# A change to a kernel

A Trainium2 kernel in raw Bass. Each change is traced through the code before it is run; then its result is given, and at the end why.

## The inputs

From the reference program:

~~~python
D_MODEL = 1024
BATCH = 1
SEQ = 1024
DEPTH = 1
HEAD_DIM = 64
FOX_HEADS = 8
FOX_WIDTH = FOX_HEADS * HEAD_DIM
MLSTM_HEADS = 8
MLSTM_QK_DIM = 32
MLSTM_V_DIM = 64
MLSTM_QK_WIDTH = MLSTM_HEADS * MLSTM_QK_DIM
MLSTM_V_WIDTH = MLSTM_HEADS * MLSTM_V_DIM
MIX_WIDTH = FOX_WIDTH + MLSTM_V_WIDTH
CONV_WIDTH = 4
FOX_BLOCK = 128
MLSTM_CHUNK = 64
SPLIT_WIDTHS = (FOX_WIDTH, FOX_WIDTH, FOX_WIDTH, FOX_HEADS,
                MLSTM_QK_WIDTH, MLSTM_QK_WIDTH, MLSTM_V_WIDTH,
                MLSTM_HEADS, MLSTM_HEADS, MLSTM_V_WIDTH)
IN_PROJ_WIDTH = sum(SPLIT_WIDTHS)
N_EXPERTS = 32
TOP_K = 4
D_EXPERT = D_MODEL
SWIGLU_ALPHA = 1.702
SWIGLU_LIMIT = 7.0
MOE_BLOCK = 128
NORM_EPS = 1e-5
kernel_name = "hymba_fox_mlstm_moe_layer"
_drawn_inputs = setup_inputs
def setup_inputs(seed: int = 0) -> dict:
    key = jax.random.key(seed)
    ks = jax.random.split(key, 20)
    n = jax.random.normal
    L = DEPTH
    return {
        "x": n(ks[0], (BATCH, SEQ, D_MODEL), jnp.float32),
        "attn_norm_w": 1.0 + 0.02 * n(ks[1], (L, D_MODEL), jnp.float32),
        "w_in": n(ks[2], (L, D_MODEL, IN_PROJ_WIDTH), jnp.float32) * D_MODEL ** -0.5,
        "fox_f_bias": 3.0 + 0.5 * n(ks[3], (L, FOX_HEADS), jnp.float32),
        "fox_q_norm_w": 1.0 + 0.02 * n(ks[4], (L, HEAD_DIM), jnp.float32),
        "fox_k_norm_w": 1.0 + 0.02 * n(ks[5], (L, HEAD_DIM), jnp.float32),
        "fox_out_norm_w": 1.0 + 0.02 * n(ks[6], (L, FOX_WIDTH), jnp.float32),
        "mlstm_conv_w": 0.5 * n(ks[7], (L, CONV_WIDTH, 2 * MLSTM_QK_WIDTH), jnp.float32),
        "mlstm_i_bias": 0.1 * n(ks[8], (L, MLSTM_HEADS), jnp.float32),
        "mlstm_f_bias": 3.0 + 0.5 * n(ks[9], (L, MLSTM_HEADS), jnp.float32),
        "mlstm_out_norm_w": 1.0 + 0.02 * n(ks[10], (L, MLSTM_V_WIDTH), jnp.float32),
        "w_out": n(ks[11], (L, MIX_WIDTH, D_MODEL), jnp.float32) * MIX_WIDTH ** -0.5,
        "moe_norm_w": 1.0 + 0.02 * n(ks[12], (L, D_MODEL), jnp.float32),
        "router_w": n(ks[13], (L, D_MODEL, N_EXPERTS), jnp.float32) * D_MODEL ** -0.5,
        "router_b": 0.01 * n(ks[14], (L, N_EXPERTS), jnp.float32),
        "expert_w_gate_up": n(ks[15], (L, N_EXPERTS, D_MODEL, 2 * D_EXPERT), jnp.float32) * D_MODEL ** -0.5,
        "expert_b_gate_up": 0.01 * n(ks[16], (L, N_EXPERTS, 2 * D_EXPERT), jnp.float32),
        "expert_w_down": n(ks[17], (L, N_EXPERTS, D_EXPERT, D_MODEL), jnp.float32) * D_EXPERT ** -0.5,
        "expert_b_down": 0.01 * n(ks[18], (L, N_EXPERTS, D_MODEL), jnp.float32),
    }
def setup_inputs(seed=0):
    import zlib
    import numpy as np
    out = dict(_drawn_inputs(seed))
    spreads = {}
    factors = {'mlstm_i_bias': 8.0, 'expert_b_gate_up': 8.0, 'expert_b_down': 8.0}
    for name, (base, spread) in spreads.items():
        noise = np.random.default_rng([zlib.crc32(name.encode()), seed]).standard_normal(out[name].shape)
        drawn = base * np.exp(spread * noise) if base else spread * noise
        out[name] = __import__('jax').numpy.asarray(drawn.astype(out[name].dtype))
    for name, factor in factors.items():
        out[name] = (out[name] * factor).astype(out[name].dtype)
    return out
~~~

## The kernel

This version passes the check below. Parts that the changes do not touch are left out, as marked.

~~~python
import math
import concourse.bass as bass
from concourse import mybir
P = 128
D = 1024
S = 1024
TT = S // P
KT = D // P
H = 8
HD = 64
QK = 32
AUG = HD + 2
SC = 2 * HD
VA = HD + 1
NE = 32
TOPK = 4
CH = 512
W_IN = 3096
EPS = 1e-5
ALPHA = 1.702
LIMIT = 7.0
NEG = -1e30
UN = 64
NW = 3 * UN
# ... lines 25 to 27 left out
NCH = 6
GU = 4
HC = CH // 2
C_FQ, C_FK, C_FV, C_FF, C_MQ, C_MV, C_MI, C_MF, C_MO = 0, 512, 1024, 1536, 1544, 2056, 2568, 2576, 2584
def layer_kernel(nc, A, out):
# ... lines 33 to 40 left out
    A_E = A_RAW + 48 * KB
# ... lines 42 to 44 left out
        def take(self, name, shape, dt=f32):
            n = 4
            for d in shape[1:]:
                n *= d
            t = nc.alloc_sbuf_tensor_at(name, shape, dt, offset=self.at)
            self.at += (n + 63) // 64 * 64
            assert self.at <= self.end, name
            return t
# ... lines 53 to 59 left out
    left = nc.sbuf_usable_end - A_E
    ext = Region(A_E, left)
    ident = ext.take("ident", [P, P])
    ones = ext.take("ones", [P, P])
    before = ext.take("before", [P, P])
# ... lines 65 to 95 left out
    bank_pairs = [nc.alloc_psum_tensor(f"banks{2 * i}_{2 * i + 1}", [P, 2 * CH], f32) for i in range(4)]
    ps = [bank_pairs[i // 2][:, (i % 2) * CH:(i % 2 + 1) * CH] for i in range(8)]
    def pair(i, n):
        return bank_pairs[i][:, 0:n]
# ... lines 100 to 126 left out
    def mm3(pe, o, lh, ll, rh, rl, start, stop):
        pe.matmul(o, lh, rh, start=start, stop=False)
        pe.matmul(o, lh, rl, start=False, stop=False)
        return pe.matmul(o, ll, rh, start=False, stop=stop)
# ... lines 131 to 153 left out
    def stage1():
        s_x = [sem("s1_x0"), sem("s1_x1")]
# ... lines 156 to 434 left out
    def stage2():
# ... lines 436 to 444 left out
        with nc.Block() as block:
# ... lines 446 to 496 left out
            def _(act):
# ... lines 498 to 500 left out
                def spread(t):
                    if t >= 2:
                        act.wait_ge(s_S, t - 1)
                    for h in range(H):
                        rows = slice(32 * (h % 4), 32 * (h % 4) + 32)
# ... lines 506 to 528 left out
            def _(dve):
# ... lines 530 to 563 left out
                for t in range(TT):
# ... lines 565 to 586 left out
                    for h in range(H):
                        j, g = h % 4, h // 4
                        rows, cols = slice(32 * j, 32 * j + 32), slice(j * VA, (j + 1) * VA)
# ... lines 590 to 692 left out
    def stage3():
# ... lines 694 to 701 left out
        with nc.Block() as block:
# ... lines 703 to 724 left out
            def _(pool):
# ... lines 726 to 742 left out
                def scale(t):
# ... lines 744 to 762 left out
            def _(act):
                act.activation(cneg[0:H], R[0:H], ACT.Copy, scale=-1.0).then_inc(s_cneg, 1)
                def turned(kind, i, g):
# ... lines 766 to 768 left out
                    if kind == "p":
# ... lines 770 to 773 left out
                        act.activation(PTS[:, slot % 4, 0, 0:w], b[:, 0:w * P].rearrange("p (j c) -> p j c", c=P), ACT.Copy).then_inc(s_hi, 1)
                    elif kind == "k":
                        act.activation(KA[:, 4 * g:4 * g + 4, tok(i)], b[:].rearrange("p (h c) -> p h c", h=4), ACT.Copy).then_inc(s_hi, 1)
                    else:
                        act.activation(QA[:, i % 2, 4 * g:4 * g + 4], b[:].rearrange("p (h c) -> p h c", h=4), ACT.Copy).then_inc(s_hi, 1)
                def values_hi(t):
                    act.wait_ge(s_vl[t % 2], 16 * (t // 2 + 1))
                    act.activation(VHL[:, t, :, 0], vraw[:, t % 2].rearrange("p (h d) -> p h d", h=H), ACT.Copy).then_inc(s_vhi, 1)
# ... lines 782 to 807 left out
            def _(dve):
                dve.tensor_copy(QB[HD:HD + 32].rearrange("p a h c -> p (a h c)"), bc(ones[HD:HD + 32, 0:1], [32, 2 * H * P])).then_inc(s_one, 1)
                dve.wait_ge(s_cneg, 1)
                dve.scalar_tensor_tensor(out=cneg2[0:H], in0=R[0:H], scalar=-1.0, in1=cneg[0:H].bitcast(f32), op0=ALU.mult, op1=ALU.subtract).then_inc(s_cneg, 1)
                def turned(kind, i, g):
# ... lines 813 to 815 left out
                    if kind == "p":
                        w = len(blocks_of(i // H, g))
                        at = PTS[:, PT_OF[kind, i, g] % 4]
                        dve.tensor_tensor(at[:, 1, 0:w], b[:, 0:w * P].rearrange("p (j c) -> p j c", c=P), at[:, 0, 0:w].bitcast(f32), ALU.subtract).then_inc(s_lo, 1)
                    elif kind == "k":
                        dve.tensor_tensor(KB_[0:HD, 4 * g:4 * g + 4, tok(i)], b[0:HD].rearrange("p (h c) -> p h c", h=4),
                                          KA[0:HD, 4 * g:4 * g + 4, tok(i)].bitcast(f32), ALU.subtract).then_inc(s_lo, 1)
                    else:
                        at = QA[HD:P, i % 2, 4 * g:4 * g + 4]
                        dve.tensor_tensor(at, b[HD:P].rearrange("p (h c) -> p h c", h=4), at.bitcast(f32), ALU.subtract).then_inc(s_lo, 1)
                def values_lo(t):
                    dve.wait_ge(s_vhi, t + 1)
                    dve.tensor_tensor(VHL[:, t, :, 1], vraw[:, t % 2].rearrange("p (h d) -> p h d", h=H), VHL[:, t, :, 0].bitcast(f32), ALU.subtract).then_inc(s_vlo, 1)
# ... lines 829 to 835 left out
                def outputs(t, g):
                    dve.wait_ge(s_pv, PT_OF["p", t * H + 4 * g + 3, t // 4] + 1)
                    dve.tensor_reduce(MIX[:, t, 4 * g * HD:(4 * g + 4) * HD].rearrange("p (h d) -> p h d", h=4),
                                      ps[6 + g].rearrange("p (h a d) -> p h d a", h=4, a=2), X, ALU.add).then_inc(s_o, 1)
# ... lines 840 to 845 left out
                def squares(t):
# ... lines 847 to 849 left out
                    dve.tensor_reduce(fsum[:, t % 2], osq[:].rearrange("p (h c) -> p h c", h=H), X, ALU.add).then_inc(s_fsum, 1)
# ... lines 851 to 964 left out
    def stage4():
# ... lines 966 to 968 left out
        s_wb, s_rw, s_x, s_st = s4("wb"), s4("rw"), [s4("x0"), s4("x1")], [s4("st0"), s4("st1")]
# ... lines 970 to 972 left out
        with nc.Block() as block:
            @block.sync
            def _(sp):
# ... lines 976 to 981 left out
                for t in range(TT + 1):
                    if t < TT:
                        if t >= 2:
                            sp.wait_ge(s_x1, t - 1)
                        sp.dma_start(xr[:, t % 2], x2[tok(t), :]).then_inc(s_x[t % 2], 16)
                    if t >= 1:
                        sp.wait_ge(s_x1, t)
                        sp.dma_start(dX1[tok(t - 1), :], x1[:, (t - 1) % 2]).then_inc(s_st[(t - 1) % 2], 16)
                        sp.wait_ge(s_h2, t)
                        sp.dma_start(dH2[tok(t - 1), :], h2[:, (t - 1) % 2]).then_inc(s_sh[(t - 1) % 2], 16)
                for i in range(2):
                    sp.wait_ge(s_st[i], 16 * TT // 2)
# ... lines 994 to 1002 left out
            def _(act):
                def mixed_hi(t):
# ... lines 1005 to 1007 left out
                    act.activation(XT[:, t % 2, 0].rearrange("p k c -> p (k c)"), pair(3, D), ACT.Copy).then_inc(s_mhi, 1)
                mixed_hi(0)
                for c in range(2):
                    for q in range(4):
                        act.wait_ge(s_raw[c][q], 16)
                        act.activation(WH[:, c, 2 * q:2 * q + 2], WRAW[:, c, 2 * q:2 * q + 2], ACT.Copy).then_inc(s_hi, 1)
                for t in range(TT + 1):
                    if t + 1 < TT:
                        mixed_hi(t + 1)
                    if t >= 1:
# ... lines 1018 to 1020 left out
                        act.activation(h2T[:].rearrange("p k c -> p (k c)"), pair(2, D), ACT.Copy).then_inc(s_h2T, 1)
# ... lines 1022 to 1027 left out
            def _(dve):
                def mixed_lo(t):
                    dve.wait_ge(s_mhi, t + 1)
                    dve.tensor_tensor(XT[:, t % 2, 1].rearrange("p k c -> p (k c)"), pair(3, D), XT[:, t % 2, 0].bitcast(f32).rearrange("p k c -> p (k c)"), ALU.subtract).then_inc(s_mlo, 1)
                mixed_lo(0)
                for c in range(2):
                    for q in range(4):
                        dve.wait_ge(s_hi, 4 * c + q + 1)
                        ks = slice(2 * q, 2 * q + 2)
                        dve.tensor_tensor(WL[:, c, ks], WRAW[:, c, ks], WH[:, c, ks].bitcast(f32), ALU.subtract).then_inc(s_w, 1)
                dve.wait_ge(s_wb, 16)
                dve.wait_ge(s_rw, 32)
                for t in range(TT):
# ... lines 1041 to 1043 left out
                    dve.wait_ge(s_x[t % 2], 16 * (t // 2 + 1))
                    if t >= 2:
                        dve.wait_ge(s_st[t % 2], 16 * (t // 2))
                        dve.wait_ge(s_ss, t - 1)
                    dve.tensor_tensor(x1[:, t % 2], xr[:, t % 2], pair(t % 2, D), ALU.add).then_inc(s_x1, 1)
# ... lines 1049 to 1054 left out
                    if t >= 1:
                        dve.wait_ge(s_l, t)
                        dve.tensor_tensor(logits[:, t - 1], ps[4][:, 0:NE], rb[:], ALU.add).then_inc(s_lg, 1)
                dve.wait_ge(s_l, TT)
                dve.tensor_tensor(logits[:, TT - 1], ps[4][:, 0:NE], rb[:], ALU.add).then_inc(s_lg, 1)
# ... lines 1060 to 1110 left out
    be = r5.take("be", [P, NE])
# ... lines 1112 to 1128 left out
    def stage5():
# ... lines 1130 to 1134 left out
        with nc.Block() as block:
            @block.sync
            def _(sp):
                sp.wait_ge(s_z, 1)
                sp.dma_start(dTok.rearrange("(s p) a -> s (p a)", p=UN), zrow[0:SBMAX + 2]).then_inc(s_zd, 16)
# ... lines 1140 to 1155 left out
                for i in range(2):
                    sp.dma_start(tokr[0:SBMAX, i * UN:(i + 1) * UN], units[i:i + SBMAX]).then_inc(s_tk, 16)
# ... lines 1158 to 1179 left out
            def _(dve):
# ... lines 1181 to 1184 left out
                dve.tensor_tensor(g4[:], m8[:, :, 0:TOPK], bc(m8[:, :, 0:1], [P, TT, TOPK]), ALU.subtract).then_inc(s_m, 1)
# ... lines 1186 to 1188 left out
                dve.tensor_reduce(selS[:], sel[:].rearrange("p (t k) e -> p t e k", k=TOPK), X, ALU.add).then_inc(s_sel, 1)
# ... lines 1190 to 1199 left out
                link(dve.tensor_tensor_scan(be[:], onesE[:], nb[:], 0.0, ALU.mult, ALU.add))
                link(dve.tensor_tensor(bs[:], be[:], nb[:], ALU.subtract))
                link(dve.scalar_tensor_tensor(out=rank[:], in0=bc(bs[:].unsqueeze(1), [P, TT, NE]), scalar=float(UN), in1=ps[0][:, 0:TT * NE].rearrange("p (t e) -> p t e", e=NE), op0=ALU.mult, op1=ALU.add))
                link(dve.tensor_tensor(rank[:], rank[:], tsum[:, 0:TT], ALU.add))
# ... lines 1204 to 1206 left out
                link(dve.tensor_reduce(posf[:], prod[:], X, ALU.add))
                dve.tensor_copy(pos[:], posf[:]).then_inc(s_pos, 1)
                link(dve.tensor_scalar(ns[:], nb[:], 0.0, None, ALU.is_gt))
                for j in range(3, S // UN, 3):
                    link(dve.scalar_tensor_tensor(out=ns[:], in0=nb[:], scalar=float(j), in1=ns[:], op0=ALU.is_gt, op1=ALU.add))
                link(dve.tensor_tensor_scan(se[:], onesE[:], ns[:], 0.0, ALU.mult, ALU.add))
                link(dve.tensor_scalar(le[:], se[:], srow[:, 0:1], None, ALU.is_le))
                link(dve.tensor_reduce(entf[:, 0:1], le[:], X, ALU.add))
                link(dve.tensor_scalar(entf[:, 0:1], entf[:, 0:1], float(NE - 1), None, ALU.min))
                link(dve.tensor_scalar(hot[:], iotaE[:], entf[:, 0:1], None, ALU.is_equal))
                link(dve.tensor_tensor(ns[:], ns[:], se[:], ALU.subtract))
                link(dve.scalar_tensor_tensor(out=ns[:], in0=ns[:], scalar=3.0, in1=bs[:], op0=ALU.mult, op1=ALU.add))
                link(dve.scalar_tensor_tensor(out=ns[:], in0=srow[:, 0:1].broadcast_to([P, NE]), scalar=3.0, in1=ns[:], op0=ALU.mult, op1=ALU.add))
                link(dve.tensor_tensor(ns[:], ns[:], hot[:], ALU.mult))
                link(dve.tensor_reduce(entf[:, 1:2], ns[:], X, ALU.add))
                link(dve.tensor_tensor(hot[:], be[:], hot[:], ALU.mult))
                link(dve.tensor_reduce(entf[:, 3:4], hot[:], X, ALU.add))
                link(dve.tensor_tensor(entf[:, 2:3], entf[:, 3:4], entf[:, 1:2], ALU.subtract))
# ... lines 1225 to 1228 left out
                dve.tensor_scalar(diag[:], ident[:, 0:SSB + 1], entf[:, 0:1], None, ALU.mult).then_inc(s_diag, 1)
                link(dve.memset(rowkey[:], -1.0))
                for g in range(4):
                    dve.tensor_scalar(rowkey[32 * g:32 * g + NE, g // 2:g // 2 + 1], srow[32 * g:32 * g + NE], -32.0 * g, None, ALU.add)
                dve.wait_ge(s_braw, 16 * 12)
                up = braw[0:64].rearrange("p (j g n) -> p j g n", j=3, g=2)[:, :, 1]
                dve.tensor_scalar(up, up, 1.0, None, ALU.add).then_inc(s_bt, 1)
                up = braw[64:128, HC:CH]
                dve.tensor_scalar(up, up, 1.0, None, ALU.add).then_inc(s_bt, 1)
                dve.wait_ge(s_bt, 2)
                dve.tensor_copy(btab[:], braw[:]).then_inc(s_bt, 1)
                dve.wait_ge(s_bt, 3)
                for at in (32, 96):
                    rows = slice(at, at + NE)
                    dve.tensor_tensor(btab[rows], braw[rows], btab[rows].bitcast(f32), ALU.subtract)
# ... lines 1244 to 1249 left out
                link(dve.tensor_reduce(gsum[:], g4[:], X, ALU.add))
# ... lines 1251 to 1260 left out
            def _(pe):
# ... lines 1262 to 1268 left out
                for g in range(2):
                    for i in range(2 * GU):
                        c, j = i // 2, i % 2
                        rows, at = slice(64 * (c // 3), 64 * (c // 3) + NE), (c % 3) * CH + g * HC + j * P
                        q, n = c // 3, 6 - 4 * (c // 3)
                        last = pe.transpose(ps[4 + q][:, (g * n + i % 6) * NE:(g * n + i % 6 + 1) * NE], braw[rows, at:at + P], ident[rows, rows])
                last.then_inc(s_bT, 1)
                pe.wait_ge(s_tk, 32)
                pe.transpose(ps[2][:, 0:SBMAX], tokr[0:SBMAX], ident[0:SBMAX, 0:SBMAX]).then_inc(s_tT, 1)
    w_gu = A["expert_w_gate_up"][0].rearrange("e (k p) n -> e p k n", p=P)
    w_dn = A["expert_w_down"][0].rearrange("e (k p) n -> e p k n", p=P)
    b_gu, b_dn = A["expert_b_gate_up"][0], A["expert_b_down"][0]
# ... lines 1281 to 1288 stand in the diff
    r6e = Region(ext.at, nc.sbuf_usable_end - ext.at)
    yb = r6e.take("yb", [P, 2, CH])
    btab = r6e.take("btab", [P, 3 * CH], f32r)
    hot_e = r6e.take("hot_e", [P, 2, P], f32r)
    r6t = Region(A_TR, 4 * KB)
    sg = r6t.take("sg", [P, 2, HC])
    qa = r6t.take("qa", [P, 2, HC])
    xg = r6e.take("xg", [P, 2, D])
# ... lines 1297 to 1301 left out
    HK = KT // 2
    TOP = ALPHA * LIMIT / (1.0 + math.exp(-ALPHA * LIMIT))
    s_raw = [nc.alloc_semaphore(f"s6_raw{i}") for i in range(3)]
    s_hi, s_w = nc.alloc_semaphore("s6_hi"), nc.alloc_semaphore("s6_w")
    def load(sp, c, e):
        for g in range(2):
            if c < GU:
                dst = RAW[:, c % 3, :, g * HC:(g + 1) * HC]
                src = w_gu[bass.ds(e, 1), :, :, g * D + c * HC:g * D + (c + 1) * HC]
            else:
                dst = RAW[:, c % 3, g * HK:(g + 1) * HK]
                src = w_dn[bass.ds(e, 1), :, g * HK:(g + 1) * HK, (c - GU) * CH:(c - GU + 1) * CH]
            sp.dma_start(dst, src.rearrange("a p k n -> p (a k) n")).then_inc(s_raw[c % 3], 16)
    def bias_of(c):
        if c < GU:
            return b_gu.rearrange("e (g n) -> e g n", g=2)[:, :, c * HC:(c + 1) * HC]
        return b_dn[:, (c - GU) * CH:(c - GU + 1) * CH]
    def bias_rows(rows, j, c):
        at = rows[:, j * CH:(j + 1) * CH]
        return at.rearrange("p (g n) -> p g n", g=2) if c < GU else at
    def split_hi(act, i, hf):
        ks = slice(hf * HK, (hf + 1) * HK)
        act.activation(VH[:, i, ks], RAW[:, i, ks], ACT.Copy).then_inc(s_hi, 1)
    def split_lo(dve, i, hf, rounded):
        dve.wait_ge(s_hi, rounded)
        ks = slice(hf * HK, (hf + 1) * HK)
        dve.tensor_tensor(VL[:, i, ks], RAW[:, i, ks], VH[:, i, ks].bitcast(f32), ALU.subtract).then_inc(s_w, 1)
    def stage6():
        def s6(n):
            return sem("s6_" + n)
        s_mm, s_ea, s_up = s6("mm"), s6("evict_act"), s6("up")
        s_waited = s6("waited")
        s_ic, s_xg, s_xT, s_xhi, s_x = s6("ic"), [s6("xg0"), s6("xg1")], s6("xT"), s6("xhi"), s6("x")
        s_a, s_aT, s_ahi, s_act = s6("a"), s6("aT"), s6("ahi"), s6("act")
        s_sg, s_clip = s6("sg"), s6("clip")
# ... lines 1337 to 1343 stand in the diff
            n = eng.value_load(nblk[0:1, 0:1], min_val=1, max_val=SSB)
            with eng.Fori(0, SSB) as s:
                with eng.If(s < n):
                    two = eng.value_load(tab[0:1, bass.ds(s, 1), 2:3], min_val=0, max_val=1)
# ... lines 1348 to 1354 left out
        with nc.Block() as block:
            @block.sync
            def _(sp):
                def wait(s_, value):
                    sp.wait_ge(s_, value)
                    sp.sem_inc(s_waited, 1)
# ... lines 1361 to 1365 left out
                def narrow(s):
                    e, en, fb = begin(s)
                    for c in range(NCH):
                        wait(s_w, s * N2 + (2 * (c + 2) + 2))
                        load(sp, (c + 5) % NCH, e if c == 0 else en)
                        if c >= GU:
                            wait(s_ea, s * N2 + (2 * c + 6))
                            for q in range(2):
                                at = (c - GU) * CH + q * HC
                                sp.dma_start(dY[bass.ds(fb * UN, P), at:at + HC], yb[:, c % 2, q * HC:(q + 1) * HC]).then_inc(s_st[c % 2], 16)
                def wide(s):
                    e, en, fb = begin(s)
                    for c in range(NCH):
                        wait(s_w, s * N2 + (2 * (c + 2) + 2))
# ... lines 1380 to 1386 stand in the diff
                for j in range(2):
                    sp.dma_start(dY[0:P, j * CH:(j + 1) * CH], yb[:, j]).then_inc(s_st[j], 16)
                for c in range(2):
                    sp.wait_ge(s_w, 2 * c + 2)
                    load(sp, c + 3, e0)
                n = superblocks(sp, narrow, wide)
                for i in range(3):
                    wait(s_raw[i], n * 64 + (64 if i < 2 else 32))
                for i in range(2):
                    wait(s_st[i], n * 32 + 16)
            @block.gpsimd
            def _(pool):
                def wait(s_, value):
                    pool.wait_ge(s_, value)
                    pool.sem_inc(s_waited, 1)
                def gather():
                    for h in range(2):
                        m = height(h)
                        pool.indirect_dma_start(xg[0:m, h], None, dH2, bass.IndirectOffsetOnAxis(ap=icur[0:m, 2 * h:2 * h + 1], axis=0)).then_inc(s_xg[h], 16)
                def biases(at, e, count):
                    pool.tensor_copy(bcur[:], btT[:, :, :, bass.ds(e, 1)].rearrange("p g i a -> p g (i a)")).then_inc(s_bcur, 1)
                    pool.tensor_copy(ecur[:], expert[:, at]).then_inc(s_ecur, 1)
                    wait(s_ecur, count)
                    pool.tensor_scalar(hot_e[:], bc(rowkey[:].unsqueeze(2), [P, 2, P]), ecur[:, 0:1], None, ALU.is_equal).then_inc(s_hot, 1)
                def begin(s):
                    fb = pool.value_load(tab[0:1, bass.ds(s + 1, 1), 1:2], min_val=0, max_val=SBMAX - 1)
                    en = pool.value_load(tab[0:1, bass.ds(s + 1, 1), 0:1], min_val=0, max_val=NE - 1)
                    wait(s_xT, s * 2 + 2)
                    wait(s_xg[1], s * 16 + 16)
                    pool.tensor_copy(icur[:], idxall[:, bass.ds(fb, 3)]).then_inc(s_ic, 1)
                    wait(s_ic, s + 2)
                    gather()
                    return en
                def narrow(s):
                    en = begin(s)
                    wait(s_bu, s + 1)
                    biases(bass.ds(s + 1, 1), en, s + 2)
                def wide(s):
                    en = begin(s)
                    for i in range(G2):
                        b = i % 2
                        wait(s_up, s * G2 + (i + 1))
                        wait(s_a, s * G2 + (2 + max(0, i - 1)))
                        pool.tensor_scalar(u1[:, b, 0:NW], zz[:, b, 1], LIMIT + 1.0, 1.0 - LIMIT, ALU.min, ALU.max).then_inc(s_clip, 1)
                    wait(s_bu, s + 1)
# ... lines 1432 to 1436 left out
                biases(slice(0, 1), e0, 1)
                n = superblocks(pool, narrow, wide)
                wait(s_xg[0], n * 16 + 16)
                wait(s_xg[1], n * 16 + 16)
# ... lines 1441 to 1455 stand in the diff
                def round_next(s, c, late=None):
                    act.wait_ge(s_mm, s * N2 + (2 * c + 2))
                    act.wait_ge(s_raw[c % 3], s * 64 + 32 * ((c + 3) // 3 + 1))
                    split_hi(act, c % 3, 0)
                    if late is not None:
                        late()
                    split_hi(act, c % 3, 1)
# ... lines 1463 to 1468 stand in the diff
                        if 1 <= c < GU:
                            act_hi(s, c - 1)
                        act.wait_ge(s_mm, s * N2 + (2 * c + 2))
                        if c < GU:
                            act.wait_ge(s_a, s * G2 + (2 + max(0, c - 1) * 2))
                            act.activation(sg[:, c % 2], ps[2 * (c % 2)][:, 0:HC], ACT.Silu, scale=ALPHA).then_inc(s_ea, 2)
                        else:
                            act.wait_ge(s_st[c % 2], s * 32 + 16)
                            act.activation(yb[:, c % 2], ps[2 * (c % 2)], ACT.Copy).then_inc(s_ea, 2)
                        if c == GU - 1:
                            round_next(s, c, lambda: act_hi(s, GU - 1))
                        else:
                            round_next(s, c)
                def wide(s):
                    begin(s)
                    act.wait_ge(s_bcur, s + 1)
                    for i in range(G2):
                        b = i % 2
                        act.wait_ge(s_mm, s * N2 + (i + 1))
                        act.activation(lo2[:, b, 0], ps[2 * b][:, NW:2 * NW], ACT.Identity, bias=bcur[:, 0, i:i + 1])
                        act.activation(lo2[:, b, 1], ps[2 * b + 1][:, NW:2 * NW], ACT.Identity, bias=bcur[:, 1, i:i + 1]).then_inc(s_ea, 1)
                        if i >= 1:
                            pair_hi(s, i - 1)
                        act.wait_ge(s_up, s * G2 + (i + 1))
                        act.activation(sg[:, b, 0:NW], zz[:, b, 0], ACT.Silu, scale=ALPHA).then_inc(s_sg, 1)
                        if i == G2 - 1:
                            pair_hi(s, i)
                        if b == 1:
# ... lines 1497 to 1506 stand in the diff
                act.activation(warm[:], onec[:], ACT.Silu).then_inc(s_warm, 1)
                superblocks(act, narrow, wide)
# ... lines 1509 to 1531 stand in the diff
                            tokens_lo(c - GU, s * 2 + (c - GU + 3))
                        if 1 <= c < GU:
                            act_lo(s, c - 1)
                        if c != GU - 1:
                            second_half(s, c)
                        if c < GU:
                            dve.wait_ge(s_ea, s * N2 + (2 * c + 6))
                            dve.wait_ge(s_a, s * G2 + (2 + max(0, c - 1) * 2))
                            dve.tensor_scalar(u1[:, b], ps[2 * b][:, HC:CH], LIMIT + 1.0, 1.0 - LIMIT, ALU.min, ALU.max).then_inc(s_up, 2)
                            dve.wait_ge(s_up, s * G2 + (2 * c + 2))
                            dve.scalar_tensor_tensor(out=qa[:, b], in0=sg[:, b], scalar=TOP, in1=u1[:, b], op0=ALU.min, op1=ALU.mult).then_inc(s_a, 2)
                        if c == GU - 1:
                            second_half(s, c)
                            act_lo(s, c)
                        first_half(s, c)
                def wide(s):
# ... lines 1548 to 1554 stand in the diff
                        dve.wait_ge(s_sg, s * G2 + (i + 1))
                        dve.scalar_tensor_tensor(out=qa[:, b, 0:NW], in0=sg[:, b, 0:NW], scalar=TOP, in1=u1[:, b, 0:NW], op0=ALU.min, op1=ALU.mult).then_inc(s_a, 1)
                        if i == G2 - 1:
                            pair_lo(s, i)
                        if b == 0:
                            second_half(s, i // 2)
                        else:
                            first_half(s, i // 2)
# ... lines 1563 to 1573 stand in the diff
            @block.tensor
            def _(pe):
                def tokens(h, arrived, taken=None):
                    m = height(h)
                    pe.wait_ge(s_xg[h], arrived)
# ... lines 1579 to 1593 stand in the diff
                def turned(s, c):
                    pe.wait_ge(s_a, s * G2 + (2 + (c + 1) * 2))
                    pe.wait_ge(s_act, s * G2 + (2 + max(0, c - 1) * 2))
                    for j in range(2):
                        last = pe.transpose(ps[4 + c % 2][:, j * P:(j + 1) * P], qa[:, c % 2, j * P:(j + 1) * P], ident[:])
                    last.then_inc(s_aT, 2)
                def begin(s):
                    pe.wait_ge(s_x, s * 2 + 2)
# ... lines 1602 to 1637 stand in the diff
                            if j == 0 and k % HK == 0:
                                pe.wait_ge(s_w, s * N2 + (2 * c + 1 + k // HK))
                            for g in range(2):
# ... lines 1641 to 1672 stand in the diff
    yk = r7.take("yk", [P, YR, TOPK, D])
    acc = r7.take("acc", [P, TT, D])
    def stage7():
        def s7(n):
            return sem("s7_" + n)
        s_x, s_k, s_a, s_o = [s7("x0"), s7("x1")], [s7(f"y{i}") for i in range(YR)], s7("acc"), s7("out")
        with nc.Block() as block:
            @block.sync
            def _(sp):
                for t in range(TT):
                    if t >= 2:
                        sp.wait_ge(s_x[t % 2], 16 * (t // 2))
                    sp.dma_start(acc[:, t], dX1[tok(t), :]).then_inc(s_x[t % 2], 16)
# ... lines 1686 to 1697 left out
            def _(dve):
                for t in range(TT):
                    dve.wait_ge(s_x[t % 2], 16 * (t // 2 + 1))
                    dve.wait_ge(s_k[t % YR], 16 * TOPK * (t // YR + 1))
                    for k in range(TOPK):
                        dve.scalar_tensor_tensor(out=acc[:, t], in0=yk[:, t % YR, k], scalar=g4[:, t, k:k + 1], in1=acc[:, t],
                                                 op0=ALU.mult, op1=ALU.add).then_inc(s_a, 1)
# ... lines 1705 to 1725 left out
~~~

## The check

Each version is built for the chip and then run in the instruction-level simulator with its race detector on. The run must end, and the outputs must be finite and agree with the reference within bounds. A version can fail by a data race, a semaphore race, a deadlock, NaN or inf, wrong values, a read of memory that it has not written, or a refusal by the build. The simulator fills memory that was never written with NaN and refuses most reads of bytes that still belong to an earlier tile.

## Change 1, to the kernel above

~~~diff
--- before.py
+++ after.py
@@ -1281,8 +1281,8 @@
     r6 = Region(A_X, 128 * KB)
     VH = r6.take("VH", [P, 3, KT, CH], f32r)
     VL = r6.take("VL", [P, 3, KT, CH], f32r)
-    T2 = r6.take("T2", [P, 2, KT, NW], f32r)
-    A2 = r6.take("A2", [P, 2, KT, NW], f32r)
+    T2 = r6.take("T2", [P, KT, 2 * NW], f32r)
+    A2 = r6.take("A2", [P, KT, 2 * NW], f32r)
     lo2 = r6.take("lo2", [P, 2, 2, NW])
     zz = r6.take("zz", [P, 2, 2, NW])
     u1 = r6.take("u1", [P, 2, HC])
@@ -1337,7 +1337,12 @@
         s_ecur, s_hot, s_bcur, s_bu = s6("expert_now"), s6("hot"), s6("bias_now"), s6("bias_used")
         s_st, s_y0, s_warm = [s6("st0"), s6("st1")], s6("y0"), s6("warm")
         held.extend([*s_raw, s_hi, s_w])
+        s_fold, s_yl = s6("fold"), s6("left_rows")
         G2, N2 = 2 * GU, 2 * NCH
+        HI, LO = (slice(0, P), slice(P, NW)), (slice(NW + UN, 2 * NW), slice(NW, NW + UN))
+        HI_ALL, LEFT = slice(0, NW), slice(P, 2 * P)
+        yfold = lo2[0:UN].rearrange("p b g n -> p (b g n)")[:, 0:CH]
+        token_bank = (pair(3, KT * P), ps[4])
         def height(h):
             return P if h == 0 else UN
         def superblocks(eng, narrow, wide):
@@ -1380,7 +1385,10 @@
                         load(sp, (c + 5) % NCH, e if c == 0 else en)
                         if c >= GU:
                             for h in range(2):
-                                wait(s_ea, s * N2 + (2 * c + h + 5))
+                                if h == 0:
+                                    wait(s_ea, s * N2 + (2 * c + 5))
+                                else:
+                                    wait(s_yl, s * 2 + (c - GU + 3))
                                 sp.dma_start(dY[bass.ds(fb * UN + h * P, height(h)), (c - GU) * CH:(c - GU + 1) * CH], yb[0:height(h), h]).then_inc(s_st[h], 16)
                 e0 = sp.value_load(tab[0:1, 0, 0:1], min_val=0, max_val=NE - 1)
                 sp.wait_ge(s_y0, 1)
@@ -1441,15 +1449,14 @@
             @block.scalar
             def _(act):
                 def tokens_hi(h, count):
-                    m = height(h)
                     act.wait_ge(s_xT, count)
-                    act.activation(T2[:, 0, :, h * P:h * P + m], pair(3, KT * m).rearrange("p (k c) -> p k c", k=KT), ACT.Copy).then_inc(s_xhi, 1)
+                    act.activation(T2[:, :, HI[h]], token_bank[h].rearrange("p (k c) -> p k c", k=KT), ACT.Copy).then_inc(s_xhi, 1)
                 def act_hi(s, c):
                     act.wait_ge(s_aT, s * G2 + (c + 1) * 2)
-                    act.activation(A2[:, 0, 2 * c:2 * c + 2, 0:P], ps[4 + c % 2][:, 0:HC].rearrange("p (k c) -> p k c", k=2), ACT.Copy, scale=1.0 / ALPHA).then_inc(s_ahi, 2)
+                    act.activation(A2[:, 2 * c:2 * c + 2, HI[0]], ps[4 + c % 2][:, 0:HC].rearrange("p (k c) -> p k c", k=2), ACT.Copy, scale=1.0 / ALPHA).then_inc(s_ahi, 2)
                 def pair_hi(s, i):
                     act.wait_ge(s_a, s * G2 + (2 + i + 1))
-                    act.activation(A2[:, 0, i], qa[:, i % 2, 0:NW], ACT.Copy, scale=1.0 / ALPHA).then_inc(s_ahi, 1)
+                    act.activation(A2[:, i, HI_ALL], qa[:, i % 2, 0:NW], ACT.Copy, scale=1.0 / ALPHA).then_inc(s_ahi, 1)
                 def begin(s):
                     act.wait_ge(s_warm, s + 1)
                     act.activation(warm[:], onec[:], ACT.Silu).then_inc(s_warm, 1)
@@ -1463,6 +1470,7 @@
                 def narrow(s):
                     begin(s)
                     act.sem_inc(s_sg, G2)
+                    act.sem_inc(s_fold, 2)
                     for c in range(NCH):
                         if c >= GU:
                             tokens_hi(c - GU, s * 2 + (c - GU + 3))
@@ -1497,10 +1505,13 @@
                             round_next(s, i // 2)
                     for c in range(GU, NCH):
                         tokens_hi(c - GU, s * 2 + (c - GU + 3))
-                        for h in range(2):
-                            act.wait_ge(s_mm, s * N2 + (2 * c + h + 1))
-                            act.wait_ge(s_st[h], s * 32 + (32 if c > GU else 16))
-                            act.activation(yb[0:height(h), h], ps[2 * (c % 2) + h][0:height(h)], ACT.Copy).then_inc(s_ea, 1)
+                        act.wait_ge(s_mm, s * N2 + (2 * c + 1))
+                        act.wait_ge(s_st[0], s * 32 + (32 if c > GU else 16))
+                        act.activation(yb[:, 0], ps[2 * (c % 2)], ACT.Copy).then_inc(s_ea, 1)
+                        act.wait_ge(s_mm, s * N2 + (2 * c + 2))
+                        act.wait_ge(s_yl, s * 2 + (c - GU + 2))
+                        act.activation(yfold, ps[2 * (c % 2) + 1][UN:2 * UN], ACT.Copy).then_inc(s_fold, 1)
+                        act.sem_inc(s_ea, 1)
                         round_next(s, c)
                 tokens_hi(0, 1)
                 tokens_hi(1, 2)
@@ -1509,23 +1520,25 @@
             @block.vector
             def _(dve):
                 def tokens_lo(h, count):
-                    m = height(h)
                     dve.wait_ge(s_xhi, count)
-                    dve.tensor_tensor(T2[:, 1, :, h * P:h * P + m], pair(3, KT * m).rearrange("p (k c) -> p k c", k=KT), T2[:, 0, :, h * P:h * P + m].bitcast(f32), ALU.subtract).then_inc(s_x, 1)
+                    dve.tensor_tensor(T2[:, :, LO[h]], token_bank[h].rearrange("p (k c) -> p k c", k=KT), T2[:, :, HI[h]].bitcast(f32), ALU.subtract).then_inc(s_x, 1)
                 def act_lo(s, c):
                     dve.wait_ge(s_ahi, s * G2 + (c + 1) * 2)
-                    dve.scalar_tensor_tensor(out=A2[:, 1, 2 * c:2 * c + 2, 0:P], in0=ps[4 + c % 2][:, 0:HC].rearrange("p (k c) -> p k c", k=2), scalar=1.0 / ALPHA,
-                                             in1=A2[:, 0, 2 * c:2 * c + 2, 0:P].bitcast(f32), op0=ALU.mult, op1=ALU.subtract).then_inc(s_act, 2)
+                    dve.scalar_tensor_tensor(out=A2[:, 2 * c:2 * c + 2, LO[0]], in0=ps[4 + c % 2][:, 0:HC].rearrange("p (k c) -> p k c", k=2), scalar=1.0 / ALPHA,
+                                             in1=A2[:, 2 * c:2 * c + 2, HI[0]].bitcast(f32), op0=ALU.mult, op1=ALU.subtract).then_inc(s_act, 2)
                 def pair_lo(s, i):
                     dve.wait_ge(s_ahi, s * G2 + (i + 1))
-                    dve.scalar_tensor_tensor(out=A2[:, 1, i], in0=qa[:, i % 2, 0:NW], scalar=1.0 / ALPHA,
-                                             in1=A2[:, 0, i].bitcast(f32), op0=ALU.mult, op1=ALU.subtract).then_inc(s_act, 1)
+                    for h in range(2):
+                        last = dve.scalar_tensor_tensor(out=A2[:, i, LO[h]], in0=qa[:, i % 2, HI[h]], scalar=1.0 / ALPHA,
+                                                        in1=A2[:, i, HI[h]].bitcast(f32), op0=ALU.mult, op1=ALU.subtract)
+                    last.then_inc(s_act, 1)
                 def second_half(s, c):
                     split_lo(dve, (c + 2) % 3, 1, s * N2 + (2 * (c + 2) + 2))
                 def first_half(s, c):
                     split_lo(dve, c % 3, 0, s * N2 + (2 * (c + 3) + 1))
                 def narrow(s):
                     dve.sem_inc(s_clip, G2)
+                    dve.sem_inc(s_yl, 2)
                     for c in range(NCH):
                         b = c % 2
                         if c >= GU:
@@ -1548,7 +1561,9 @@
                     for i in range(G2):
                         b = i % 2
                         dve.wait_ge(s_ea, s * N2 + (i + 5))
-                        dve.tensor_tensor(zz[:, b], bank_pairs[b].rearrange("p (g n) -> p g n", g=2)[:, :, 0:NW], lo2[:, b], ALU.add).then_inc(s_up, 1)
+                        sums = bank_pairs[b].rearrange("p (g n) -> p g n", g=2)
+                        dve.tensor_tensor(zz[:, b, :, HI[0]], sums[:, :, HI[0]], lo2[:, b, :, UN:NW], ALU.add)
+                        dve.tensor_tensor(zz[:, b, :, HI[1]], sums[:, :, HI[1]], lo2[:, b, :, 0:UN], ALU.add).then_inc(s_up, 1)
                         if i >= 1:
                             pair_lo(s, i - 1)
                         dve.wait_ge(s_clip, s * G2 + (i + 1))
@@ -1563,11 +1578,15 @@
                     for c in range(GU, NCH):
                         tokens_lo(c - GU, s * 2 + (c - GU + 3))
                         second_half(s, c)
+                        dve.wait_ge(s_fold, s * 2 + (c - GU + 1))
+                        dve.wait_ge(s_st[1], s * 32 + (32 if c > GU else 16))
+                        dve.tensor_tensor(yb[0:UN, 1], ps[2 * (c % 2) + 1][0:UN], yfold, ALU.add).then_inc(s_yl, 1)
                         first_half(s, c)
                 dve.memset(yb[:], 0.0).then_inc(s_y0, 1)
                 dve.sem_inc(s_a, 2)
                 dve.sem_inc(s_ea, 4)
                 dve.sem_inc(s_act, 2)
+                dve.sem_inc(s_yl, 2)
                 tokens_lo(0, 1)
                 tokens_lo(1, 2)
                 superblocks(dve, narrow, wide)
@@ -1579,15 +1598,19 @@
                     if taken is not None:
                         pe.wait_ge(s_x, taken)
                         pe.sem_inc(s_waited, 1)
-                    per = CH // m
                     for k in range(KT):
-                        last = pe.transpose(ps[6 + k // per][:, (k % per) * m:(k % per + 1) * m], xg[0:m, h, k * P:(k + 1) * P], ident[0:m, 0:m])
+                        last = pe.transpose(token_bank[h][:, k * m:(k + 1) * m], xg[0:m, h, k * P:(k + 1) * P], ident[0:m, 0:m])
                     last.then_inc(s_xT, 1)
-                def product(s, o, c, m, left, ks):
+                def product(s, o, c, left, ks):
                     for k in ks:
                         if k % HK == 0:
                             pe.wait_ge(s_w, s * N2 + (2 * c + 1 + k // HK))
-                        last = mm3(pe, o, left[:, 0, k, m], left[:, 1, k, m], VH[:, c % 3, k], VL[:, c % 3, k], False, k == KT - 1)
+                        last = mm3(pe, o, left[:, k, HI[0]], left[:, k, LO[0]], VH[:, c % 3, k], VL[:, c % 3, k], False, k == KT - 1)
+                    return last
+                def left_product(o, c, ks):
+                    for k in ks:
+                        pe.matmul(o, A2[:, k, LEFT], VL[:, c % 3, k], start=k == 0, stop=False)
+                        last = pe.matmul(o, A2[:, k, LEFT], VH[:, c % 3, k], start=False, stop=k == KT - 1)
                     return last
                 def bias_in(o, c, m):
                     return pe.matmul(o, hot_e[:, c // 3, 0:m], btab[:, (c % 3) * CH:(c % 3 + 1) * CH], start=True, stop=False)
@@ -1602,36 +1625,36 @@
                     pe.wait_ge(s_hot, s + 1)
                 def narrow(s):
                     begin(s)
-                    rows = slice(0, P)
                     for c in range(NCH):
                         if c >= GU:
-                            tokens(c - GU, s * 16 + 32, s * 2 + (c - GU + 2))
+                            tokens(c - GU, s * 16 + 32, s * 2 + 2)
                         pe.wait_ge(s_ea, s * N2 + (2 * c + 2))
                         if c >= 2:
                             pe.wait_ge(s_up, s * G2 + 2 * (c - 1))
                         o = ps[2 * (c % 2)]
                         biased = bias_in(o, c, P)
                         if c < GU:
-                            product(s, o, c, rows, T2, range(KT)).then_inc(s_mm, 2)
+                            product(s, o, c, T2, range(KT)).then_inc(s_mm, 2)
                             if c >= 1:
                                 turned(s, c - 1)
                         elif c == GU:
                             pe.wait_ge(s_act, s * G2 + (2 + (GU - 2) * 2))
-                            product(s, o, c, rows, A2, range(HK))
+                            product(s, o, c, A2, range(HK))
                             turned(s, GU - 1)
                             pe.wait_ge(s_act, s * G2 + (2 + (GU - 1) * 2))
-                            product(s, o, c, rows, A2, range(HK, KT - 2))
+                            product(s, o, c, A2, range(HK, KT - 2))
                             pe.wait_ge(s_act, s * G2 + (2 + G2))
-                            product(s, o, c, rows, A2, range(KT - 2, KT)).then_inc(s_mm, 2)
+                            product(s, o, c, A2, range(KT - 2, KT)).then_inc(s_mm, 2)
                         else:
                             biased.then_inc(s_bu, 1)
-                            product(s, o, c, rows, A2, range(KT)).then_inc(s_mm, 2)
+                            product(s, o, c, A2, range(KT)).then_inc(s_mm, 2)
                 def wide(s):
                     begin(s)
                     for i in range(G2):
                         c, j = i // 2, i % 2
                         if i < 2:
                             pe.wait_ge(s_ea, s * N2 + (2 * i + 2))
+                            pe.wait_ge(s_yl, s * 2 + (i + 1))
                         else:
                             pe.wait_ge(s_up, s * G2 + (i - 1))
                         for k in range(KT):
@@ -1641,32 +1664,34 @@
                                 o = ps[2 * j + g]
                                 col = slice(g * HC + j * P, g * HC + (j + 1) * P)
                                 if k == KT - 1:
-                                    pe.matmul(o[:, 0:NW], VL[:, c % 3, k, col], T2[:, 0, k], start=False, stop=False)
-                                last = pe.matmul(o[:, 0:2 * NW].rearrange("p (a n) -> p a n", a=2), VH[:, c % 3, k, col], T2[:, :, k], start=k == 0, stop=k == KT - 1)
+                                    pe.matmul(o[:, HI_ALL], VL[:, c % 3, k, col], T2[:, k, HI_ALL], start=False, stop=False)
+                                last = pe.matmul(o[:, 0:2 * NW], VH[:, c % 3, k, col], T2[:, k], start=k == 0, stop=k == KT - 1)
                                 if k < KT - 1:
-                                    pe.matmul(o[:, 0:NW], VL[:, c % 3, k, col], T2[:, 0, k], start=False, stop=False)
+                                    pe.matmul(o[:, HI_ALL], VL[:, c % 3, k, col], T2[:, k, HI_ALL], start=False, stop=False)
                         last.then_inc(s_mm, 1)
                     pe.sem_inc(s_aT, G2)
                     for c in range(GU, NCH):
-                        tokens(c - GU, s * 16 + 32, s * 2 + (c - GU + 2))
+                        tokens(c - GU, s * 16 + 32, s * 2 + 2)
                         pe.wait_ge(s_up, s * G2 + (c - GU + 7))
-                        for h in range(2):
-                            m = height(h)
-                            o = ps[2 * (c % 2) + h][0:m]
-                            biased = bias_in(o, c, m)
-                            if c == NCH - 1 and h == 1:
-                                biased.then_inc(s_bu, 1)
-                            if c == GU and h == 0:
-                                pe.wait_ge(s_act, s * G2 + (2 + HK))
-                                product(s, o, c, slice(0, m), A2, range(HK))
-                                for k in range(HK, KT):
-                                    pe.wait_ge(s_act, s * G2 + (2 + k + 1))
-                                    last = product(s, o, c, slice(0, m), A2, [k])
-                            else:
-                                last = product(s, o, c, slice(h * P, h * P + m), A2, range(KT))
-                            last.then_inc(s_mm, 1)
+                        o = ps[2 * (c % 2)]
+                        bias_in(o, c, P)
+                        if c == GU:
+                            pe.wait_ge(s_act, s * G2 + (2 + HK))
+                            product(s, o, c, A2, range(HK))
+                            for k in range(HK, KT):
+                                pe.wait_ge(s_act, s * G2 + (2 + k + 1))
+                                last = product(s, o, c, A2, [k])
+                        else:
+                            last = product(s, o, c, A2, range(KT))
+                        last.then_inc(s_mm, 1)
+                        o = ps[2 * (c % 2) + 1]
+                        left_product(o, c, range(KT - 1))
+                        biased = pe.matmul(o[0:UN], hot_e[:, c // 3, 0:UN], btab[:, (c % 3) * CH:(c % 3 + 1) * CH], start=False, stop=False)
+                        if c == NCH - 1:
+                            biased.then_inc(s_bu, 1)
+                        left_product(o, c, [KT - 1]).then_inc(s_mm, 1)
                 tokens(0, 16)
-                tokens(1, 16, 1)
+                tokens(1, 16)
                 superblocks(pe, narrow, wide)
     YR = 4
     r7 = Region(A_X, 128 * KB)
~~~

### Trace

1. Hunks in order.
 - T2 and A2 become [P, KT, 384] from [P, 2, KT, 192].
 - New: s_fold, s_yl, HI/LO, LEFT, `yfold` (a view of lo2) and `token_bank` (banks 6,7 and bank 4).
 - SP: the store of `yb[0:64, 1]` waits on s_yl.
 - ACT: tokens_hi, act_hi and pair_hi get new slices; narrow adds 2 to s_fold; wide evicts bank `2*(c%2)` to yb and rows 64:128 of the next bank to yfold, then does `act.sem_inc(s_ea, 1)`.
 - DVE: tokens_lo, act_lo and pair_lo get new slices; narrow adds 2 to s_yl; zz comes in two adds; a new add makes `yb[0:UN, 1]`; the prologue adds 2 to s_yl.
 - PE: tokens go to token_bank; product loses its row argument; left_product is new; wide waits on s_yl for i<2; the prologue tokens(1) loses its wait.

2. Slices. UN=64, NW=192, P=128. HI = 0:128 and 128:192; LO = 256:384 and 192:256. The row is hi0, hi1, lo1, lo0, 384 columns, each piece once. LEFT = 128:256 is hi1 beside lo1. Element totals of T2 and A2 stay 2*8*192 = 8*384, so no space changes.

3. Gate/up product. `o[:, 0:2 * NW]` is 384 fp32, inside one 2 KiB bank. Columns 192:384 hold lo1 then lo0, and ACT copies them with bias to lo2. zz takes HI[0] + lo2[UN:NW] (lo0) and HI[1] + lo2[0:UN] (lo1). The values match. The first add carries no increment; the second does, on the same strict FIFO engine, as the two lo2 activations already do.

4. Down product. left_product with 128 stationary columns gives hi1*(VL+VH) on rows 0:64 and lo1*(VL+VH) on rows 64:128. k=0 has start=True on the whole bank, and every later one adds. The bias goes with start=False onto rows 0:64 only, once, where bits are set. The fold adds rows 64:128 to rows 0:64. The values are right, with one extra small term. yfold is 64 rows by 512 out of 768, all written by ACT before DVE reads. The add takes one PSUM and one SBUF input, both at partition 0.

5. Token banks. Does tokens(1) in bank 4 meet the narrow `turned` use of ps[4]? At c=5 PE has already waited s_act for 2+G2, so act_lo of c=2 and 3 is over. In the next superblock, turned(s,0) follows begin's `s_x >= s*2 + 2`, which includes tokens_lo(1). The lowered wait `s*2 + 2` at c=5 covers the previous readers of both halves. The prologue pair uses different banks. Closed.

6. s_yl counts. Start 2; each superblock adds 2. After wide superblock s: c=4 brings 2s+3, c=5 brings 2s+4. SP waits `s * 2 + (c - GU + 3)`: 2s+3 and 2s+4, exact. ACT before writing yfold waits 2s+2 at c=4 and 2s+3 at c=5: the prior reader is done each time. s_fold: DVE waits 2s+1 and 2s+2, exact. The next wide superblock t=s+1 on PE waits 2t+1 for i=0 and 2t+2 for i=1. 2t+1 = 2s+3 is the c=4 add only, enough for banks 0,1; 2t+2 is the c=5 add, enough for banks 2,3. Banks 0 to 3 close.

7. yfold is also lo2. Inside one superblock: ACT writes yfold at c=4 after `act.wait_ge(s_up, s * G2 + (i + 1))` with i=7, so DVE has finished reading lo2 in zz. Closed.

8. Across superblocks, wide s then wide t=s+1: does anything hold ACT's first `lo2[:, b, 0]` write (b=0, flat 0:192 of the same rows) until DVE has read yfold for c=5 (flat 0:512)? ACT, after writing yfold at c=5, meets these waits:
 - round_next(s,5): s_mm 12s+12, from PE; s_raw[2] at 64s+96, the load SP issues at its c=3.
 - begin(t): s_warm, ACT's own.
 - `act.wait_ge(s_bcur, s + 1)`: Pool, after s_bu, which PE raises in c=5's left product, before ACT's fold.
 - s_mm 12t+1: PE's i=0.

9. PE's i=0 chain: begin(t) waits s_x 2t+2, raised by tokens_lo(1), which DVE issues before the c=5 add; s_hot, from Pool. Then s_ea >= 12t+2, which is 12s+14: base 12s+4, eight from the i loop, two at c=4, so c=4. Then s_yl >= 2t+1, again c=4. s_w >= 12t+1 and 12t+2 come from first_half(s,3) and second_half(s,4), both before the c=5 add. None is raised by the c=5 add or anything behind it. The add also waits `s_st[1] >= 32s+32`, the c=4 store, so it can be late. The 2t+2 wait stands only at i=1, after i=0 has raised s_mm. So ACT's lo2 write of superblock t and DVE's yfold read of superblock s are unordered: a write-after-read race in SBUF. Had the pair been wide then narrow, lo2 would not be written and nothing would clash.

10. Are two wide superblocks in a row met? 1024*4 assignments over 32 experts average 128 each; wide takes three units of 64, so experts above 128 are common and adjacent ones very probable. The lines making `two` are left out.

11. `act.sem_inc(s_ea, 1)`. Does it stay behind the yb activation that raises s_ea to 12s+13, which SP awaits? Between them ACT waits on s_mm and s_yl, neither raised by that eviction. The Trainium skill's PSUM page says an increment on a sequencer instruction can fire while the engine's earlier work is in flight. If sem_inc is such an instruction, SP's wait could be met by either increment: a possible semaphore race. The printed lines do not show how it is issued. The narrow-path `dve.sem_inc(s_yl, 2)` and `act.sem_inc(s_fold, 2)` after a wide superblock have the same shape.

12. yb[0:64, 1] reuse. DVE waits s_st[1] for 32s+16 and 32s+32 before its add, and narrow's stores still add two per superblock to each s_st. Closed. The SP load at each c is untouched. left_product's last matmul raises s_mm to 2c+2, matching ACT's wait.

13. Ranking. The arithmetic, slices and banks hold. The strongest fault is step 9: the yfold alias has no edge from its last reader to the next superblock's lo2 write. Step 11's is earlier in time but depends on how sem_inc issues. The forecast is a data race on lo2.

Verdict before the run: it fails with a data race (chance of passing: 30 in 100).

### Result

The version failed with a semaphore race.

~~~text
SemaphoreRace: SP (I-8056) waits for semaphore $106 s6_evict_act >= 13, which can be met by Activation (I-8758) (incremented it to 13) and also by Activation (I-8766) (incremented it to 14): on hardware the wait may pass after either.
~~~

## Trying a fix

Step 11: SP's wait for 13 is its c=4 wait in superblock 0; I-8758 is the yb activation, I-8766 `act.sem_inc(s_ea, 1)`. One counted activation can raise both. Its narrow-path s_fold and s_yl increments need waits too; step 9's lo2 overwrite needs a wait on s_yl.

~~~diff
--- before.py
+++ after.py
@@ -1471,4 +1471,5 @@
                     begin(s)
                     act.sem_inc(s_sg, G2)
+                    act.wait_ge(s_fold, s * 2)
                     act.sem_inc(s_fold, 2)
                     for c in range(NCH):
@@ -1491,4 +1492,5 @@
                     begin(s)
                     act.wait_ge(s_bcur, s + 1)
+                    act.wait_ge(s_yl, s * 2 + 2)
                     for i in range(G2):
                         b = i % 2
@@ -1508,9 +1510,8 @@
                         act.wait_ge(s_mm, s * N2 + (2 * c + 1))
                         act.wait_ge(s_st[0], s * 32 + (32 if c > GU else 16))
-                        act.activation(yb[:, 0], ps[2 * (c % 2)], ACT.Copy).then_inc(s_ea, 1)
+                        act.activation(yb[:, 0], ps[2 * (c % 2)], ACT.Copy).then_inc(s_ea, 2)
                         act.wait_ge(s_mm, s * N2 + (2 * c + 2))
                         act.wait_ge(s_yl, s * 2 + (c - GU + 2))
                         act.activation(yfold, ps[2 * (c % 2) + 1][UN:2 * UN], ACT.Copy).then_inc(s_fold, 1)
-                        act.sem_inc(s_ea, 1)
                         round_next(s, c)
                 tokens_hi(0, 1)
@@ -1539,4 +1540,5 @@
                 def narrow(s):
                     dve.sem_inc(s_clip, G2)
+                    dve.wait_ge(s_yl, s * 2 + 2)
                     dve.sem_inc(s_yl, 2)
                     for c in range(NCH):
~~~

The yb activation now takes s_ea from 12 to 14, and totals stay 12 per superblock. Banks 1 and 3 remain guarded by s_yl. Each narrow bulk increment follows all earlier counts, and lo2 is rewritten only after both adds of the superblock before. No new wait depends on its own waiter, so a deadlock is unlikely. The remaining risk is a fault hidden behind the first, in the new banks or slices. Chance of passing: 80 in 100.

The patched version passed the check.

The run confirms that the four hunks together remove the reported race; it proves no hunk alone, and the patched version was not run on a chip. "No new wait depends on its own waiter" is too wide: both narrow waits are for counts that include increments of the waiting engine itself. Those stand earlier in its program order, so the waits cannot block it for ever. The patch cures the fault: the eviction's own completion raises both counts. Of the change, only the bare `act.sem_inc(s_ea, 1)` is taken back. The new wait in wide gives up only the overlap of the first lo2 writes with the last add, and that overlap is step 9's race. PE's i=0 wait on s_yl, raised to `s * 2 + 2`, would order them too.

## Why change 1 failed

The deciding rule is on the Trainium skill's PSUM page: semaphore operations are sequencer instructions, and the sequencer waits only until earlier instructions are dispatched. Before the change both `s_ea` increments were attached to evictions.

A chip could be harmed too: SP could store a stale yb. The left product in between closes the window only while ACT keeps up with PE; if ACT is late, s_mm already stands at 10 and the bare increment follows at once.

The trace in hindsight. Step 11 reached the pair and the rule, but step 13 wrongly ranked it below step 9 and forecast a data race, because "If sem_inc is such an instruction" was left open. The same page answers this: it lists semaphore operations as sequencer instructions, and the printed line attaches the increment to no activation. The fault is also met at c=4 of the first wide superblock, before any second superblock exists.

Step 6 called the s_fold and s_yl counts "exact" without asking which increment could supply each count. Step 11 partly corrected this. The patched version keeps both bulk increments and puts a wait for all earlier counts in front of each.

The second fault, the yfold read against the next superblock's lo2 write, holds on a recount: PE's i=0 needs s_ea 12s+14, s_yl 2s+3 and s_w 12s+13 and 12s+14, all raised without the c=5 add. No run reports it, and whether two wide superblocks follow each other rests on lines that are left out. The patched version does not have it: wide waits `act.wait_ge(s_yl, s * 2 + 2)` before its first lo2 write.

To carry over. When a change adds a bare `sem_inc` to a semaphore that other instructions also raise, check each wait that does not count the bare increment. It is safe if the increment is ordered after that wait, or after the increments that the wait counts; standing later in the same engine's program than the activation or other engine instruction that raises the count gives neither order.
